# A change to a kernel

A Trainium2 kernel in raw Bass. Each change is traced through the code before it is run; then its result is given, and at the end why.

## The inputs

From the reference program:

~~~python
D_MODEL = 1024
BATCH = 1
SEQ = 256
DEPTH = 2
GRID_W = 64
CTX_LEN = 256
N_MIXERS = 3
EXPAND = 2
D_INNER = EXPAND * D_MODEL
NORM_EPS = 1e-6
RWKV_HEAD = 64
RWKV_HEADS = D_INNER // RWKV_HEAD
RWKV_DECAY_LORA = 64
RWKV_ICLR_LORA = 64
RWKV_VRES_LORA = 32
RWKV_N_MU = 6
RWKV_GN_EPS = 64e-5
HYENA_EMB = 33
HYENA_FILTER_WIDTH = 64
HYENA_SIN_W = 1.0
HYENA_FAST_DECAY = 0.3
HYENA_SLOW_DECAY = 1.5
HYENA_TARGET = 1e-2
HGRN_KEY = 128
HGRN_HEADS = D_INNER // HGRN_KEY
HGRN_VAL = D_INNER // HGRN_HEADS
HGRN_CHUNK = 32
D_MIX = D_MODEL
CHUNK = 128
A_GROUPS = 4
A_WIDTH = D_MIX // 4
A_HEAD = A_WIDTH // A_GROUPS
B_GROUPS = 4
B_WIDTH = D_MIX // 4
CONV_W = 3
C_HEADS = 4
C_WIDTH = D_MIX // 2
C_HEAD = C_WIDTH // C_HEADS
ROPE_BASE = 10000.0
D_PROJ = 2 * A_WIDTH + 3 * B_WIDTH + 4 * C_WIDTH
D_FF = 2816
MACARON = 0.5
EPS = 1e-6
_drawn_inputs = setup_inputs
def setup_inputs(seed=0):
    out = dict(first_inputs(seed))
    for name, value in second_inputs(seed + 1).items():
        if name != "x":
            out[name + "_2"] = value
    return out
def setup_inputs(seed=0):
    import zlib
    import numpy as np
    out = dict(_drawn_inputs(seed))
    spreads = {}
    factors = {'l0_a0': 3.077, 'l0_ln_b': 6.067}
    for name, (base, spread) in spreads.items():
        noise = np.random.default_rng([zlib.crc32(name.encode()), seed]).standard_normal(out[name].shape)
        drawn = base * np.exp(spread * noise) if base else spread * noise
        out[name] = jnp.asarray(drawn.astype(out[name].dtype))
    for name, factor in factors.items():
        out[name] = (out[name] * factor).astype(out[name].dtype)
    return out
~~~

## The kernel

This version passes the check below. Parts that the changes do not touch are left out, as marked.

~~~python
from contextlib import ExitStack
import numpy as np
import concourse.bass as bass
from concourse import mybir
ALU = mybir.AluOpType
ACT = mybir.ActivationFunctionType
AX = mybir.AxisListType
F32 = mybir.dt.float32
F32R = mybir.dt.float32r
P = 128
D = 1024
KT = D // P
S = 256
# ... lines 14 to 23 left out
CH = 64
AW = 256
CW = 512
CHEADS = 4
# ... lines 28 to 49 left out
class Ring:
    def __init__(self, ph, buf):
        self.ph, self.buf, self.pieces = ph, buf, []
        self.counts = [0] * SLOTS
    def load(self, sp, parts, free):
# ... lines 55 to 58 left out
        for dst, src in parts(self.buf[:, slot, :]):
            sp.dma_start(dst, src).then_inc(self.ph[f"panel_landed_{slot}"], 16)
# ... lines 61 to 67 left out
class Program:
    def __init__(self, nc, ctx, a, out):
# ... lines 70 to 73 left out
        self.psum = ctx.enter_context(nc.psum_tensor("psum", [P, 8, WIDE], F32))
# ... lines 75 to 79 left out
        self.half = sb("half", 16)
# ... lines 81 to 98 left out
    def load_start(self):
        nc = self.nc
        with self.phase() as ph:
# ... lines 102 to 107 left out
            def _(dve):
                dve.memset(self.half[:, :], -0.5).then_inc(ph["constants_set"], 1)
# ... lines 110 to 118 left out
    def norm_dve_stats(self, ph, dve, x, n=NT):
# ... lines 120 to 124 left out
    def norm_pool(self, ph, pool, n=NT):
        pool.wait_ge(ph["mean_square"], 1)
        pool.tensor_tensor(self.rstd[:, 0:n], self.ms[:, 0:n], self.half[:, 0:n], ALU.pow).then_inc(ph["rstd_ready"], 1)
    def norm_dve_scale(self, ph, dve, x, n=NT):
# ... lines 129 to 131 left out
    def norm_pe(self, ph, pe, bank=4):
# ... lines 133 to 138 left out
    def norm_act(self, ph, act, scale, bias=None, bank=4, at=0):
# ... lines 140 to 144 left out
    def norm_dve_turn(self, ph, dve, scale, bias=None, bank=4, at=0):
        for k in range(KT):
            if k // 2 % 2 == 1:
                dve.wait_ge(ph["turned"], (k // 2 + 1) * 2)
                src = self.psum[:, bank + k // 2, k % 2 * S:(k % 2 + 1) * S]
                if bias is None:
                    ins = dve.tensor_scalar(self.hT[:, k, at:at + S], src, scale[:, k:k + 1], None, ALU.mult)
                else:
                    ins = dve.tensor_scalar(self.hT[:, k, at:at + S], src, scale[:, k:k + 1], bias[:, k:k + 1], ALU.mult, ALU.add)
# ... lines 154 to 157 left out
    def mixer(self, l):
        a, psum, hT, ident = self.a, self.psum, self.hT, self.ident
# ... lines 160 to 162 left out
        with ExitStack() as ctx:
# ... lines 164 to 183 left out
            with self.phase() as ph:
                ring = Ring(ph, self.ring)
                @ph.block.sync
                def _(sp):
                    for i, (c, w) in enumerate(zip(order, width)):
                        def parts(slot):
                            yield (slot.rearrange("p (k n) -> p k n", n=WIDE)[:, :, 0:w],
                                   a["w_in_2"][bass.ds(l, 1)].rearrange(kp, p=P)[:, :, c:c + w])
                        ring.load(sp, parts, (ph["proj_ready"], [2, 4, 6, 8][i - SLOTS] if i >= SLOTS else 0))
                    for i in range(2):
                        def parts(slot):
                            yield (slot.rearrange("p (k n) -> p k n", n=D),
# ... lines 196 to 198 left out
                def _(act):
                    with self.nc.allow_non_contiguous_dma(reason="small vectors"):
# ... lines 201 to 211 left out
                        for dst, src in loads:
                            act.dma_start(dst, src).then_inc(ph["small_in"], 16)
# ... lines 214 to 217 left out
                    for t in range(NT):
                        act.wait_ge(ph["proj_ready"], 5 + t)
                        act.activation(v[:, t, :], psum[:, t, :], ACT.Copy).then_inc(ph["v_ready"], 1)
# ... lines 221 to 231 left out
                def _(pool):
# ... lines 233 to 235 left out
                    for n, (var_in, out_sem, cnt) in enumerate(((ph["var_a"], ph["rs_a"], 8), (ph["var_c"], ph["rs_c"], 8))):
                        pool.wait_ge(var_in, 1)
                        pool.tensor_tensor(rs[:, 8 * n:8 * n + 8], var[:, 8 * n:8 * n + 8], self.half[:, 0:8], ALU.pow).then_inc(out_sem, 1)
                @ph.block.vector
                def _(dve):
# ... lines 241 to 246 left out
                    dve.tensor_tensor(wsT[:, :, :], psum[:, 7, :].rearrange("p (g t) -> p g t", g=4),
                                      causal[:, :].unsqueeze(1).to_broadcast([P, 4, P]), ALU.mult).then_inc(ph["ws_ready"], 1)
                    for i in range(2):
                        for t in range(NT):
                            n = 2 * i + t
                            dve.wait_ge(ph["proj_ready"], n + 1)
                            src = psum[:, n, :].rearrange("p (h d) -> p h d", h=CHEADS)
# ... lines 254 to 256 left out
                            dve.tensor_tensor(m1v, src, rope[:, i, 0, t, :].unsqueeze(1).to_broadcast([P, CHEADS, P]), ALU.mult).then_inc(ph["rope_parts"], 1)
                            for o in (0, HEAD):
                                dve.tensor_tensor(m2v[:, :, o:o + HEAD], src[:, :, HEAD - o:P - o],
                                                  rope[:, i, 1, t, o:o + HEAD].unsqueeze(1).to_broadcast([P, CHEADS, HEAD]), ALU.mult).then_inc(ph["rope_parts"], 1)
# ... lines 261 to 263 left out
                    dve.tensor_tensor(kz[:, :].rearrange("p (h d) -> p h d", h=CHEADS), qk[:, 1, 0, :].rearrange("p (h d) -> p h d", h=CHEADS),
                                      zeta[:, :].unsqueeze(2).to_broadcast([P, CHEADS, P]), ALU.mult).then_inc(ph["kz_ready"], 1)
# ... lines 266 to 279 left out
                    dve.tensor_tensor(va[:, :, :], va[:, :, :], gain_a[:, :].unsqueeze(1).to_broadcast([P, NT, AW]), ALU.mult).then_inc(ph["va_normed"], 1)
# ... lines 281 to 328 left out
                def _(pe):
# ... lines 330 to 333 left out
                    def by_token(i, bank, c0=0, n=WIDE, at=0, one=False):
                        w = panel(i)
                        for t in range(NT):
                            dst = psum[:, bank, at + t * n:at + (t + 1) * n] if one else psum[:, bank + t, :]
                            for k in range(KT):
                                mm = pe.matmul(dst, hT[:, k, t * P:(t + 1) * P], w[:, k, c0:c0 + n], start=(k == 0), stop=(k == KT - 1))
# ... lines 340 to 364 left out
                    pe.wait_ge(ph["v_ready"], 2)
# ... lines 366 to 393 left out
                    for t in range(NT):
                        for h in range(CHEADS):
                            hs = slice(h * P, (h + 1) * P)
                            mm = pe.matmul(psum[:, 2 + t, hs], pT[:, t, h, :], v[:, t, hs], start=True, stop=(t == 0))
                            if t:
                                mm = pe.matmul(psum[:, 2 + t, hs], qx[:, h, :], kv[:, hs], start=False, stop=True)
# ... lines 400 to 426 left out
    def finish(self, normed=True):
        x, a = self.x, self.a
        with ExitStack() as ctx:
            gain = ctx.enter_context(self.nc.sbuf_tensor([P, D], F32))
            with self.phase() as ph:
                @ph.block.sync
                def _(sp):
                    if normed:
                        sp.dma_start(gain[:, :], a["final_norm_2"].partition_broadcast(P)).then_inc(ph["gain_in"], 16)
                    for t in range(NT):
                        if normed:
                            sp.wait_ge(ph["y_ready"], t + 1)
# ... lines 439 to 446 left out
                def _(dve):
# ... lines 448 to 450 left out
                    for t in range(NT):
                        dve.scalar_tensor_tensor(out=self.xn[:, t, :], in0=x[:, t, :], scalar=self.rstd[:, t:t + 1], in1=gain[:, :],
                                                 op0=ALU.mult, op1=ALU.mult).then_inc(ph["y_ready"], 1)
    def ffn(self, l, norm, wg, wu, wd):
        a, psum = self.a, self.psum
# ... lines 456 to 459 left out
        with ExitStack() as ctx:
# ... lines 461 to 465 left out
            with self.phase() as ph:
                ring = Ring(ph, self.ring)
                @ph.block.sync
                def _(sp):
                    for j in range(panels):
                        def parts(slot):
                            slot = slot.rearrange("p (k n) -> p k n", n=WIDE)
                            for w, o in ((wg, 0), (wu, S)):
                                yield slot[:, :, o:o + S], a[w][bass.ds(l, 1)].rearrange(kp, p=P)[:, :, j * S:(j + 1) * S]
                        ring.load(sp, parts, (ph["w_split"], per * (j - SLOTS + 1)))
                    for q, f0 in enumerate(range(0, FT, per)):
                        n = min(per, FT - f0)
                        def parts(slot):
                            yield (slot[:, 0:n * D].rearrange("p (k n) -> p k n", n=D),
# ... lines 480 to 546 left out
                def _(pe):
                    self.norm_pe(ph, pe)
                    for j in range(panels):
                        for q in range(per):
# ... lines 551 to 555 left out
                            for kk in range(2):
# ... lines 557 to 559 left out
                                for i in range(2):
                                    for o in (0, S):
                                        at = slice(o + i * P, o + (i + 1) * P)
# ... lines 563 to 566 left out
                    for f in range(FT):
# ... lines 568 to 572 left out
                        for t in range(NT):
                            for n in range(2):
                                ws = slice(n * WIDE, (n + 1) * WIDE)
# ... lines 576 to 610 left out
    def adaln(self, l, conds):
        a, psum = self.a, self.psum
        with ExitStack() as ctx:
# ... lines 614 to 616 left out
            with self.phase() as ph:
                ring = Ring(ph, self.ring)
                @ph.block.sync
                def _(sp):
                    for j in range(panels):
                        def parts(slot):
                            yield (slot.rearrange("p (k n) -> p k n", n=WIDE),
# ... lines 624 to 646 left out
                def _(dve):
# ... lines 648 to 660 left out
                    for n in range(2):
                        s = slice(n * WIDE, (n + 1) * WIDE)
# ... lines 663 to 679 left out
    def out_first(self, l, uT):
        a, psum = self.a, self.psum
        BUFS = 4
        with ExitStack() as ctx, self.phase() as ph:
# ... lines 684 to 688 left out
            def _(sp):
                for q in range(ET // 4):
                    def parts(slot):
                        yield (slot.rearrange("p (k n) -> p k n", n=D),
# ... lines 693 to 740 left out
    def rwkv_mixes(self, mix, lora, cols):
        a, psum, hT = self.a, self.psum, self.hT
        groups = [(0, "r", S), (1, "k", 2 * S), (2, "v", 2 * S), (3, "g", S), (4, "w", 2 * S), (5, "a", 2 * S)]
        with ExitStack() as ctx:
# ... lines 745 to 749 left out
            with self.phase() as ph:
# ... lines 751 to 754 left out
                def _(dve):
                    n = 0
                    def diff(dst, other, own):
                        nonlocal n
                        dve.tensor_tensor(dst, other, own, ALU.subtract).then_inc(ph["shifted"], 1)
                        n += 1
                    def edge(dst, own):
                        nonlocal n
                        dve.tensor_scalar(dst, own, -1.0, None, ALU.mult).then_inc(ph["shifted"], 1)
# ... lines 764 to 789 left out
                    for g, name, w in groups[4:] + groups[:4]:
                        dst = loras[name] if name in loras else mix[name]
                        if name == "a":
                            dve.wait_ge(ph["lora_ready"], 1)
                        for k in range(KT):
                            dve.scalar_tensor_tensor(out=dst[:, k, 0:w], in0=xx[:, k, 0:w], scalar=cols[:, g * KT + k:g * KT + k + 1],
# ... lines 796 to 810 left out
    def rwkv_room(self, sb):
        C, XC, BD = self.C, self.XC, self.BD
# ... lines 813 to 815 left out
        def carve(*shape):
            n = int(np.prod(shape))
            q = 0 if at[0] + n <= left[0] else 1
            if at[q] + n > left[q]:
                return sb(*shape)[(slice(None),) * (1 + len(shape))]
# ... lines 821 to 832 left out
        r.U = [self.hT[:, 2 * z:2 * z + 2, :].rearrange("p k (c n) -> p (k c) n", n=BD) for z in range(2)]
        r.T = [self.hT[:, 4 + 2 * z:6 + 2 * z, :].rearrange("p k (c n) -> p (k c) n", n=BD) for z in range(2)]
        r.R = [self.xn[:, z, :].rearrange("p (c n) -> p c n", n=BD) for z in range(2)]
# ... lines 836 to 839 left out
        r.bbd, r.kbd = [carve(C, BD) for _ in range(2)], [carve(C, BD) for _ in range(2)]
        r.B = r.bbd
        r.Vt = carve(C, BD)
        r.vbd = r.kbd[0]
        r.K, r.KK = carve(2 * S), carve(2 * S)
        r.L, r.sig, r.al, r.kd, r.E3 = ([carve(2 * S) for _ in range(2)] for _ in range(5))
        r.E1, r.E2 = r.L, r.sig
        r.kw, r.kn = self.xn[:, 1, 0:2 * S], self.xn[:, 1, 2 * S:4 * S]
        r.Rr, r.V, r.G, r.Gs, r.Gh, r.BV = (carve(S) for _ in range(6))
# ... lines 849 to 855 left out
    def rwkv_step(self, r, head, tail, mix, lora, prm, uT):
        a, psum, ident = self.a, self.psum, self.ident
        C, XC, BD = self.C, self.XC, self.BD
        DECAY = float(np.exp(-0.5))
        LEVELS = 5
        order = [list(range(XC, C)) + list(range(XC)), list(range(C - 1, XC - 1, -1)) + list(range(XC - 1, -1, -1))]
        heads = (slice(0, CH), slice(CH, P))
        doing_head, doing_tail = head is not None, tail is not None
# ... lines 864 to 868 left out
        def four(v, half):
            return v[:, 4 * half:4 * half + 4, :]
        def bank(b):
            return psum[:, b, :].rearrange("p (c n) -> p c n", n=BD)
        def chunks(v):
            return v.rearrange("p (c s) -> p c s", s=CH)
        with self.phase() as ph:
            def load_weights(sp):
                wv = a["l0_w_in"].rearrange("(k p) n -> p k n", p=P)
                for j in (1, 0, 3, 2):
                    sp.dma_start(r.w[:, :, j, :], wv[:, :, bass.ds(tail * P + j * E, P)]).then_inc(ph[f"w{j}_in"], 16)
                    if j == 2:
                        if doing_head:
                            sp.wait_ge(ph["u_made"], 4 * LEVELS)
                        sp.dma_start(r.w2, a["l0_w2"].rearrange("z r e -> (z r) e")[:, bass.ds(tail * P, P)]).then_inc(ph["lora_in"], 16)
                        sp.dma_start(r.a2, a["l0_a2"].rearrange("z r e -> (z r) e")[:, bass.ds(tail * P, P)]).then_inc(ph["lora_in"], 16)
            @ph.block.sync
            def _(sp):
                if doing_tail:
                    load_weights(sp)
                if doing_head:
                    sp.wait_ge(ph["u_out"], 1)
                    sp.dma_start(uT[:, bass.ds(head, 1), :].rearrange("p a s -> p (a s)"), r.uo).then_inc(ph["u_stored"], 16)
                    sp.wait_ge(ph["u_stored"], 16)
            @ph.block.tensor
            def _(pe):
                def project():
                    def whole(j, name, b, o, n):
                        for k in range(KT):
                            if k == 0:
                                pe.wait_ge(ph[f"w{j}_in"], 16)
                            mm = pe.matmul(psum[:, b, o:o + n], r.w[:, k, j, :], mix[name][:, k, 0:n], start=(k == 0), stop=(k == KT - 1))
                            if k == KT - 1:
                                mm.then_inc(ph["proj_ready"], 1)
                            if n == 2 * S or k % 2:
                                yield
                    def rank(what, z, b):
                        zs = slice(LORA * z, LORA * z + LORA)
                        pe.matmul(psum[:, b, :], {"w": r.w2, "a": r.a2}[what][zs, :], lora[what][zs, :], start=True, stop=True).then_inc(ph["lora_ready"], 1)
                    yield from whole(1, "k", 4, 0, 2 * S)
                    pe.wait_ge(ph["lora_in"], 32)
                    rank("w", 0, 7)
# ... lines 911 to 932 stand in the diff
                    rank("a", 1, 7)
                    yield
                    yield from value
                work = project() if doing_tail else iter(())
                if doing_head:
                    for z in range(2):
                        mm = pe.matmul(psum[:, 7, 0:S], self.same_head[:, :], r.prod[z], start=(z == 0), stop=(z == 1))
                    mm.then_inc(ph["bonus_made"], 1)
                    for j in range(4):
                        z, half = j // 2, j % 2
# ... lines 943 to 952 stand in the diff
                    for m in range(LEVELS):
                        for j in range(4):
                            z, half = j // 2, j % 2
                            pe.wait_ge(ph["b_ready"], j + 1)
                            pe.wait_ge(ph["u_level"], 4 * m + j + 1)
                            pe.wait_ge(ph["t_level"], 4 * m + j + 1)
                            for c in range(4):
                                cc = 4 * half + c
                                mm = pe.matmul(psum[:, j, c * BD:(c + 1) * BD], r.B[z][:, cc, :], r.U[z][:, cc, :], start=True, stop=True)
                            mm.then_inc(ph["r_made"], 1)
                        for j in range(4):
                            z, half = j // 2, j % 2
                            pe.wait_ge(ph["r_level"], 4 * m + j + 1)
                            for c in range(4):
                                cc = 4 * half + c
                                mm = pe.matmul(psum[:, 4 + j, c * BD:(c + 1) * BD], r.T[z][:, cc, :], r.R[z][:, cc, :], start=True, stop=True)
                            mm.then_inc(ph["u_made"], 1)
                        if m < LEVELS - 1:
                            for j in range(4):
                                z, half = j // 2, j % 2
                                pe.wait_ge(ph["u_level"], 4 * (m + 1) + j + 1)
# ... lines 974 to 980 stand in the diff
                            ak = r.ax[z][:, c, 1, :] if c < XC else r.akc[z][:, c - XC, :]
                            if n:
# ... lines 983 to 996 stand in the diff
                            if n < C - 1:
                                pe.matmul(psum[:, z, 2 * BD:3 * BD], r.btok[z][:, c, :], r.Us[z], start=True, stop=False)
                                pe.matmul(psum[:, z, 2 * BD:3 * BD], r.ktok[z][:, c, :], r.Vt[:, c, :], start=False, stop=True).then_inc(ph[f"state_made_{z}"], 1)
                        for z in range(2):
                            c = order[z][n]
                            if c < XC:
                                ys = psum[:, 2 + z, c * BD:(c + 1) * BD]
# ... lines 1004 to 1036 stand in the diff
                                if c % 4 == 3:
                                    mm.then_inc(ph["tok_turned"], 1)
                        pe.wait_ge(ph["ar_laid"], 7 * z + 7)
                        for c in range(C):
                            n = z * C + c
                            b = (0, 1, 6)[n % 3]
                            if n >= 3:
                                pe.wait_ge(ph["a_ready"], n - 2)
                            elif n == 0:
                                pe.wait_ge(ph["v_ready"], 3)
                                if doing_head:
                                    pe.wait_ge(ph["rooted"], 1)
                                    pe.wait_ge(ph["centred"], 1)
                            if c < XC:
                                ar = r.ar[z][:, c, :, :].rearrange("p q n -> p (q n)")
                                pe.matmul(psum[:, b, 0:2 * BD], r.bbd[z][:, c, :], ar, start=True, stop=True)
                                mm = pe.matmul(psum[:, b, 2 * BD:4 * BD], r.kbd[z][:, c, :], ar, start=True, stop=True)
                            else:
                                pe.matmul(psum[:, b, 0:BD], r.bbd[z][:, c, :], a_of(z, c), start=True, stop=True)
                                mm = pe.matmul(psum[:, b, 2 * BD:3 * BD], r.kbd[z][:, c, :], a_of(z, c), start=True, stop=True)
                            mm.then_inc(ph["a_made"], 1)
            @ph.block.scalar
            def _(act):
                def take():
                    act.wait_ge(ph["proj_ready"], 1)
                    act.activation(r.K, psum[:, 4, :], ACT.Copy).then_inc(ph["k_ready"], 1)
                    yield
                    act.wait_ge(ph["lora_ready"], 1)
                    act.wait_ge(ph["cur_ready"], 2)
                    act.activation(r.sig[0], psum[:, 7, :], ACT.Sigmoid, bias=col(W0)).then_inc(ph["sig_ready"], 1)
                    yield
                    act.wait_ge(ph["proj_ready"], 3)
                    if doing_head:
                        act.wait_ge(ph["gate_kept"], 1)
                    act.activation(r.Rr, psum[:, 5, 0:S], ACT.Copy).then_inc(ph["r_ready"], 1)
                    act.activation(r.G, psum[:, 5, S:2 * S], ACT.Copy).then_inc(ph["graw_ready"], 1)
                    act.activation(r.Gs, psum[:, 5, S:2 * S], ACT.Sigmoid).then_inc(ph["g_ready"], 1)
                    act.wait_ge(ph["lora_ready"], 2)
                    act.activation(r.al[0], psum[:, 7, :], ACT.Sigmoid, bias=col(A0)).then_inc(ph["sig_ready"], 1)
                    yield
# ... lines 1077 to 1080 left out
                    yield
                    act.wait_ge(ph["lora_ready"], 4)
                    act.activation(r.al[1], psum[:, 7, :], ACT.Sigmoid, bias=col(A0 + 1)).then_inc(ph["sig_ready"], 1)
                    yield
                work = take() if doing_tail else iter(())
                if doing_head:
                    for j in range(4):
                        act.wait_ge(ph["b_turned"], j + 1)
                        act.activation(four(r.B[j // 2], j % 2), bank(j), ACT.Copy).then_inc(ph["b_ready"], 1)
                    for m in range(LEVELS):
                        for j in range(4):
                            z, half = j // 2, j % 2
# ... lines 1093 to 1095 left out
                            act.activation(four(r.T[z], half), bank((4 if m == 0 else 0) + j), ACT.Copy).then_inc(ph["t_level"], 1)
                    for n in range(C):
# ... lines 1098 to 1107 left out
                        if n in (2, 3, 5, 6, 7):
                            next(work, None)
                for _ in work:
                    pass
                if doing_tail:
                    act.wait_ge(ph["proj_ready"], 4)
                    act.wait_ge(ph["zeroed"], 1)
                    for h in range(2):
                        act.activation(r.vbd[heads[h], :, h * CH:(h + 1) * CH], chunks(psum[heads[h], 6, :]), ACT.Copy).then_inc(ph["v_ready"], 1)
                    if doing_head:
                        act.wait_ge(ph["bonus_read"], 1)
                    act.activation(r.V, psum[:, 6, 0:S], ACT.Copy).then_inc(ph["v_ready"], 1)
# ... lines 1120 to 1124 left out
                        act.activation(r.E2[z], r.E2[z], ACT.Exp, scale=-DECAY).then_inc(ph["e_ready"], 1)
                    for q in range(2):
                        act.wait_ge(ph["v_turned"], q + 1)
                        act.activation(four(r.Vt, q), bank(4 + q), ACT.Copy).then_inc(ph["vt_ready"], 1)
                if doing_head:
                    act.wait_ge(ph["var_made"], 1)
                    act.activation(r.cen, psum[:, 1, 0:S], ACT.Sqrt, bias=self.gn_eps[:, 0:1]).then_inc(ph["rooted"], 1)
                if doing_tail:
                    for z in range(2):
                        for q in range(4):
                            act.wait_ge(ph["tok_turned"], 4 * z + q + 1)
                            act.activation(four((r.btok, r.ktok)[q // 2][z], q % 2), bank((4, 5, 7, 2)[q]), ACT.Copy).then_inc(ph["tok_ready"], 1)
            @ph.block.gpsimd
            def _(pool):
                if doing_head:
                    pool.tensor_tensor(r.Gh, r.G, r.Gs, ALU.mult).then_inc(ph["gate_kept"], 1)
                if not doing_tail:
                    return
                if doing_head:
                    pool.wait_ge(ph["r_made"], 4 * LEVELS)
                for t in r.bbd:
                    pool.memset(t[:, :, :], 0.0).then_inc(ph["zeroed"], 1)
                if not doing_head:
                    for t in (*r.kbd, r.ac[0], r.ac[1]):
                        pool.memset(t[:, :, :], 0.0).then_inc(ph["zeroed"], 1)
                    for t in (r.ar[0], r.ar[1]):
                        pool.memset(t[:, :, :, :], 0.0).then_inc(ph["zeroed"], 1)
                pool.wait_ge(ph["kk_weighted"], 1)
                pool.tensor_tensor(r.kn, r.kw, r.kw, ALU.mult).then_inc(ph["kk_squared"], 1)
                for z in range(2):
                    pool.wait_ge(ph["l_ready"], 2 * z + 2)
                    pool.tensor_tensor(r.E2[z], r.L[z], r.sig[z], ALU.subtract).then_inc(ph["lex_ready"], 1)
                    pool.wait_ge(ph["kd_scaled"], z + 1)
                    pool.tensor_tensor(r.kd[z], r.kd[z], r.K, ALU.mult).then_inc(ph["kd_ready"], 1)
                for z in range(2):
                    pool.wait_ge(ph["kk_ready"], 1)
                    if z:
                        pool.wait_ge(ph["bk_laid"], 4)
                    pool.tensor_tensor(r.al[z], r.al[z], r.KK, ALU.mult).then_inc(ph["b_vec"], 1)
                    pool.wait_ge(ph["e_ready"], 3 * z + 1)
# ... lines 1165 to 1176 stand in the diff
                            laid += 1
                pool.wait_ge(ph["bk_laid"], 8)
                for z in range(2):
                    pool.wait_ge(ph["r_ready"], 1)
                    if doing_head:
                        pool.wait_ge(ph["bonus_made"], 1)
                    pool.tensor_tensor(r.prod[z], r.kd[z][:, 0:S], r.Rr, ALU.mult).then_inc(ph["prod_raw"], 1)
                for z in range(2):
                    pool.wait_ge(ph["prod_raw"], z + 1)
                    pool.tensor_scalar(r.prod[z], r.prod[z], col(RK), None, ALU.mult).then_inc(ph["prod_ready"], 1)
            @ph.block.vector
            def _(dve):
                def prepare():
                    dve.tensor_copy(r.cur[:, 0:9], prm[:, 0:9, bass.ds(tail, 1)].rearrange("p j a -> p (j a)")).then_inc(ph["cur_ready"], 1)
                    dve.wait_ge(ph["cur_ready"], 1)
                    dve.tensor_scalar(r.cur[:, OMK:OMK + 1], r.cur[:, KA:KA + 1], -1.0, 1.0, ALU.mult, ALU.add).then_inc(ph["cur_ready"], 1)
                    dve.wait_ge(ph["cur_ready"], 2)
                    yield
                    dve.wait_ge(ph["k_ready"], 1)
                    dve.tensor_scalar(r.kw, r.K, col(KKW), None, ALU.mult).then_inc(ph["kk_weighted"], 1)
                    yield
                    dve.wait_ge(ph["kk_summed"], 1)
                    dve.tensor_scalar(r.KK, psum[:, 4, :], 1e-24, None, ALU.max).then_inc(ph["kk_floored"], 1)
                    yield
                    dve.wait_ge(ph["sig_ready"], 1)
                    self.decay_sums(ph, dve, r, 0)
                    yield
                    dve.wait_ge(ph["sig_ready"], 2)
                    dve.tensor_scalar(r.kd[0], r.al[0], col(KA), col(OMK), ALU.mult, ALU.add).then_inc(ph["kd_scaled"], 1)
                    dve.wait_ge(ph["kk_rooted"], 1)
                    dve.reciprocal(r.kn, r.KK).then_inc(ph["kk_inverse"], 1)
                    yield
                    dve.wait_ge(ph["kk_inverse"], 1)
                    dve.tensor_tensor(r.KK, r.kw, r.kn, ALU.mult).then_inc(ph["kk_ready"], 1)
                    dve.wait_ge(ph["sig_ready"], 3)
                    self.decay_sums(ph, dve, r, 1)
                    yield
                    dve.wait_ge(ph["sig_ready"], 4)
                    dve.tensor_scalar(r.kd[1], r.al[1], col(KA), col(OMK), ALU.mult, ALU.add).then_inc(ph["kd_scaled"], 1)
                    yield
# ... lines 1217 to 1233 stand in the diff
                            dve.wait_ge(ph["r_made"], 4 * m + j + 1)
                            dve.tensor_tensor(four(r.R[z], half), bank(j), self.level[:, z, m + 1, :].unsqueeze(1).to_broadcast([P, 4, BD]),
                                              ALU.mult).then_inc(ph["r_level"], 1)
                        for j in range(4):
                            z, half = j // 2, j % 2
                            dve.wait_ge(ph["u_made"], 4 * m + j + 1)
                            dve.tensor_tensor(four(r.U[z], half), bank(4 + j), four(r.U[z], half), ALU.add).then_inc(ph["u_level"], 1)
                    next(work, None)
                    for n in range(C):
                        for z in range(2):
                            dve.wait_ge(ph[f"u_made_{z}"], n + 1)
                            if n:
                                dve.wait_ge(ph[f"state_made_{z}"], n)
                                if order[z][n - 1] < XC:
                                    dve.wait_ge(ph[f"y_made_{z}"], n - XC)
                            dve.tensor_copy(r.Us[z], psum[:, z, BD:2 * BD]).then_inc(ph[f"u_{z}"], 1)
                        for z in range(2):
                            if n == C - 1:
                                continue
                            c = order[z][n]
                            dve.wait_ge(ph[f"state_made_{z}"], n + 1)
                            if c < XC:
                                dve.wait_ge(ph[f"y_made_{z}"], n - XC + 1)
                            if n == 0:
                                dve.tensor_scalar(r.St[z], psum[:, z, 2 * BD:3 * BD], r.D[:, z, c:c + 1], None, ALU.mult).then_inc(ph[f"state_{z}"], 1)
                            else:
                                dve.wait_ge(ph[f"ds_{z}"], n)
                                dve.scalar_tensor_tensor(out=r.St[z], in0=psum[:, z, 2 * BD:3 * BD], scalar=r.D[:, z, c:c + 1], in1=r.DS[z],
                                                         op0=ALU.mult, op1=ALU.add).then_inc(ph[f"state_{z}"], 1)
                        if n >= 3:
                            next(work, None)
                        if n == C - 1:
                            next(work, None)
                    for z in range(2):
                        dve.wait_ge(ph[f"y_made_{z}"], XC)
                    for h in range(2):
                        dve.tensor_copy(chunks(r.cen[heads[h], :]), bank(2)[heads[h], :, h * CH:(h + 1) * CH]).then_inc(ph["y_half"], 1)
                    for h in range(2):
                        dve.wait_ge(ph["y_half"], h + 1)
                        dve.tensor_tensor(chunks(r.y[heads[h], :]), bank(3)[heads[h], :, h * CH:(h + 1) * CH], chunks(r.cen[heads[h], :]), ALU.add).then_inc(ph["y_ready"], 1)
                for _ in work:
                    pass
                if doing_head:
                    dve.wait_ge(ph["mean_made"], 1)
                    dve.wait_ge(ph["y_ready"], 2)
# ... lines 1279 to 1281 left out
                if doing_tail:
                    dve.wait_ge(ph["kk_ready"], 1)
                    dve.wait_ge(ph["zeroed"], 2 if doing_head else 8)
                    for z in range(2):
                        dve.wait_ge(ph["e_ready"], 3 * z + 3)
                        for h in range(2):
                            hs, cs = heads[h], slice(h * CH, (h + 1) * CH)
                            for dst, o in ((r.ar[z][hs, :, 0, cs], 0), (r.ac[z][hs, :, cs], S)):
                                dve.scalar_tensor_tensor(out=dst, in0=chunks(r.KK[hs, o:o + S]), scalar=-1.0, in1=chunks(r.E2[z][hs, o:o + S]),
                                                         op0=ALU.mult, op1=ALU.mult).then_inc(ph["ar_laid"], 1)
                            dve.tensor_tensor(r.ar[z][hs, :, 1, cs], chunks(r.Rr[hs, :]), chunks(r.E1[z][hs, 0:S]), ALU.mult).then_inc(ph["ar_laid"], 1)
                        dve.tensor_copy(r.D[:, z, :], chunks(r.E1[z])[:, :, CH - 1 if z == 0 else 0]).then_inc(ph["ar_laid"], 1)
                    for z in range(2):
                        for c in range(C):
# ... lines 1296 to 1298 left out
                            dve.tensor_tensor(r.R[z][:, c, :], psum[:, b, 0:BD], self.strict[:, z, 1, :], ALU.mult).then_inc(ph["aab_ready"], 1)
# ... lines 1300 to 1304 left out
                        if z == 0 and doing_head:
                            self.rwkv_gate(ph, dve, r, head, uT)
                elif doing_head:
# ... lines 1308 to 1314 left out
    def rwkv_gate(self, ph, dve, r, head, uT):
# ... lines 1316 to 1324 left out
        dve.wait_ge(ph["bonus_read"], 1)
        dve.tensor_tensor(yn, yn, r.BV, ALU.add).then_inc(ph["gn_scaled"], 1)
# ... lines 1327 to 1329 left out
    def rwkv_layer(self):
        a = self.a
        self.C, self.XC, self.BD = 2 * S // CH, S // CH, 2 * CH
        self.adaln(0, 2)
        with ExitStack() as ctx:
            u_dram = self.nc.dram_tensor("u_scratch", [P, ET, S], F32, kind="Internal").ap()
            with ExitStack() as inner:
# ... lines 1337 to 1357 left out
                with ExitStack() as cst:
                    sb = self.scratch(cst)
                    self.strict, self.level, self.no_start = sb(2, 3, P), sb(2, 6, P), sb(S)
                    self.same_head, self.head_mean, self.gn_eps = sb(P), sb(P), sb(1)
                    room = self.rwkv_room(sb)
                    with self.phase() as ph:
                        @ph.block.sync
                        def _(sp):
                            for dst, name in ((self.strict[:, :, :, :], "k_strict"), (self.level[:, :, :, :], "k_level"), (self.no_start[:, :], "k_no_start"),
                                              (self.same_head[:, :], "k_same_head"), (self.head_mean[:, :], "k_head_mean")):
                                sp.dma_start(dst, a[name]).then_inc(ph["constants_in"], 16)
# ... lines 1369 to 1387 left out
        a, psum = self.a, self.psum
# ... lines 1389 to 1435 left out
    def hyena_tiles(self, i, U, h_hi, h_lo, hdn, prm, dft, idft, uT):
        a, psum, ident = self.a, self.psum, self.ident
        BUFS = 4
        with ExitStack() as ctx:
            sb = self.scratch(ctx)
            w_hi, w_lo = self.split_pair(ctx, BUFS, KT, P)
            cur = sb(U, 13)
            fw, win = [sb(2, P) for _ in range(2)], [sb(NT, P) for _ in range(2)]
            pad = [sb(3, S + 2) for _ in range(2)]
            gate, conv = [sb(S) for _ in range(2)], [sb(3, S) for _ in range(2)]
# ... lines 1446 to 1451 left out
            with self.phase() as ph:
                @ph.block.sync
                def _(sp):
                    wv = a["l1_w_in"].rearrange("(k p) n -> p k n", p=P)
                    for u in range(U):
                        ct = i * U + u
# ... lines 1458 to 1467 left out
                def _(pe):
                    def piece(u, j):
                        if u >= U:
# ... lines 1471 to 1482 left out
                    for u in range(U):
# ... lines 1484 to 1503 left out
                        for src, o in ((fsum, 0), (fdif, S)):
                            for t in range(NT):
                                mm = pe.matmul(psum[:, 7, o:o + S], src[:, t, :], dft[:, t, o:o + S], start=(t == 0), stop=(t == NT - 1))
# ... lines 1507 to 1521 left out
                def _(act):
                    def load(u):
                        if u >= U:
# ... lines 1525 to 1533 left out
                        act.activation(gate[d][:, :], psum[:, b + 1, S:2 * S], ACT.Silu).then_inc(ph["copied"], 1)
                    def round_piece(u, j):
                        if u >= U:
# ... lines 1537 to 1548 left out
                    for u in range(U):
# ... lines 1550 to 1569 left out
                def _(dve):
                    for u in range(U):
                        dve.tensor_copy(cur[:, u, :], prm[:, :, bass.ds(i * U + u, 1)].rearrange("p j a -> p (j a)")).then_inc(ph["cur_ready"], 1)
                    def rest_of_piece(u, j):
                        if u >= U:
# ... lines 1575 to 1577 left out
                    def convolve(u):
                        if u >= U:
# ... lines 1580 to 1599 left out
                    dve.wait_ge(ph["cur_ready"], U)
                    for u in range(U):
# ... lines 1602 to 1604 left out
                        dve.tensor_tensor(hw[:, :, :, :], psum[:, 4, :].rearrange("p (t b n) -> p t b n", t=NT, b=2),
                                          win[d][:, :, :].unsqueeze(2).to_broadcast([P, NT, 2, P]), ALU.mult).then_inc(ph["windowed"], 1)
# ... lines 1607 to 1620 left out
                        for m, o in ((m1, 0), (m2, S)):
                            dve.tensor_tensor(m[:, :, :], AB[:, :, :], psum[:, 7, o:o + S].unsqueeze(1).to_broadcast([P, 2, S]), ALU.mult).then_inc(ph["cd_read"], 1)
# ... lines 1623 to 1639 left out
                        dve.tensor_tensor(uT[:, bass.ds(i * U + u, 1), :].rearrange("p a s -> p (a s)"), long[:, :], gate[d][:, :], ALU.mult).then_inc(ph["tile_done"], 1)
                        rest_of_piece(u + 2, 3)
                    dve.wait_ge(ph["tile_done"], U)
    def hyena_layer(self):
        a = self.a
        U = 8
# ... lines 1646 to 1648 left out
        if True:
            with ExitStack() as inner:
# ... lines 1651 to 1677 left out
                with self.nc.Fori(0, ET // U) as i:
                    self.hyena_tiles(i, U, h_hi, h_lo, hdn, prm3, dft, idft, uT)
# ... lines 1680 to 1697 left out
def constants():
    f = np.float32
    pos = np.arange(S, dtype=f)
    half = P // 2
    inv = (f(10000.0) ** (-np.arange(half, dtype=f) / f(half))).astype(f)
# ... lines 1703 to 1711 left out
    j, h = t % CH, t // CH
    same = h[:, None] == h[None, :]
    before = np.stack([j[:, None] < j[None, :], j[:, None] > j[None, :]])
    upto = np.stack([j[:, None] <= j[None, :], j[:, None] >= j[None, :]])
    strict = np.stack([upto & same, before & same, upto & same], 2)
    level = np.stack([np.stack([b & same & (j[:, None] // m // 2 == j[None, :] // m // 2) & (j[:, None] // m != j[None, :] // m)
                                for m in (1, 2, 4, 8, 16, 32)]) for b in before])
    no_start = np.broadcast_to(np.arange(S) % CH != 0, (P, S))
# ... lines 1720 to 1727 left out
    return {
# ... lines 1729 to 1733 left out
        "k_level": level.transpose(2, 0, 1, 3).astype(f),
        "k_no_start": no_start.astype(f),
        "k_same_head": same.astype(f),
        "k_head_mean": (same / CH).astype(f),
# ... lines 1738 to 1750 left out
def kernel(**inputs):
    import concourse.bacc as bacc
    from concourse.bass_utils import run_bass_kernel_spmd
# ... lines 1754 to 1763 left out
~~~

## The check

Each version is built for the chip and then run in the instruction-level simulator with its race detector on. The run must end, and the outputs must be finite and agree with the reference within bounds. A version can fail by a data race, a semaphore race, a deadlock, NaN or inf, wrong values, a read of memory that it has not written, or a refusal by the build. The simulator fills memory that was never written with NaN and refuses most reads of bytes that still belong to an earlier tile.

## Change 1, to the kernel above

~~~diff
--- before.py
+++ after.py
@@ -911,22 +911,22 @@
                     yield
                     yield from whole(0, "r", 5, 0, S)
                     gate = whole(3, "g", 5, S, S)
-                    for _ in range(2):
-                        next(gate)
-                        yield
+                    yield from gate
                     pe.wait_ge(ph["k_ready"], 1)
                     pe.wait_ge(ph["kk_squared"], 1)
                     pe.matmul(psum[:, 4, :], self.same_head[:, :], r.kn, start=True, stop=True).then_inc(ph["kk_summed"], 1)
                     yield
-                    yield from gate
                     pe.wait_ge(ph["sig_ready"], 1)
                     rank("a", 0, 7)
                     yield
+                    value = whole(2, "v", 6, 0, 2 * S)
+                    for _ in range(2):
+                        next(value)
+                        yield
                     pe.wait_ge(ph["kk_floored"], 1)
                     rank("w", 1, 4)
                     yield
-                    value = whole(2, "v", 6, 0, 2 * S)
-                    for _ in range(4):
+                    for _ in range(2):
                         next(value)
                         yield
                     pe.wait_ge(ph["sig_ready"], 2)
@@ -943,10 +943,11 @@
                         for c in range(4):
                             mm = pe.transpose(psum[:, j, c * BD:(c + 1) * BD], r.R[z][:, 4 * half + c, :], ident[:, :])
                         mm.then_inc(ph["b_turned"], 1)
-                    pe.wait_ge(ph["bonus_read"], 1)
                     for j in range(4):
                         z, half = j // 2, j % 2
                         pe.wait_ge(ph["u_level"], j + 1)
+                        if j == 3:
+                            pe.wait_ge(ph["bonus_read"], 1)
                         for c in range(4):
                             mm = pe.transpose(psum[:, 4 + j, c * BD:(c + 1) * BD], r.U[z][:, 4 * half + c, :], ident[:, :])
                         mm.then_inc(ph["t_turned"], 1)
@@ -974,7 +975,7 @@
                                 for c in range(4):
                                     mm = pe.transpose(psum[:, j, c * BD:(c + 1) * BD], r.U[z][:, 4 * half + c, :], ident[:, :])
                                 mm.then_inc(ph["t_turned"], 1)
-                    pe.wait_ge(ph["u_level"], 4 * (LEVELS + 1))
+                    pe.wait_ge(ph["r_level"], 4 * LEVELS)
                     for n in range(C):
                         for z in range(2):
                             c = order[z][n]
@@ -983,14 +984,15 @@
                                 pe.wait_ge(ph[f"state_{z}"], n)
                                 pe.matmul(psum[:, z, 0:BD], a_of(z, c), r.St[z], start=True, stop=False)
                             pe.matmul(psum[:, z, 0:BD], ak, r.Vt[:, c, :], start=(n == 0), stop=True).then_inc(ph[f"rhs_made_{z}"], 1)
+                        if n == 0:
+                            pe.wait_ge(ph["u_level"], 4 * (LEVELS + 1))
                         next(work, None)
                         for z in range(2):
                             c = order[z][n]
                             pe.wait_ge(ph[f"rhs_{z}"], n + 1)
                             pe.matmul(psum[:, z, BD:2 * BD], r.U[z][:, c, :], r.Rs[z], start=True, stop=True).then_inc(ph[f"u_made_{z}"], 1)
                         next(work, None)
-                        if n < 6:
-                            next(work, None)
+                        next(work, None)
                         for z in range(2):
                             c = order[z][n]
                             pe.wait_ge(ph[f"u_{z}"], n + 1)
@@ -1004,33 +1006,33 @@
                                 pe.matmul(ys, r.St[z], r.ar[z][:, c, 1, :], start=True, stop=False)
                                 pe.matmul(ys, r.Us[z], r.ax[z][:, c, 0, :], start=False, stop=False)
                                 pe.matmul(ys, r.Vt[:, c, :], r.ax[z][:, c, 2, :], start=False, stop=True).then_inc(ph[f"y_made_{z}"], 1)
-                        if n < 6:
+                        if n < 5:
                             next(work, None)
                 for _ in work:
                     pass
+                if doing_head:
+                    pe.wait_ge(ph["y_ready"], 2)
+                    pe.matmul(psum[:, 0, 0:S], self.head_mean[:, :], r.y, start=True, stop=True).then_inc(ph["mean_made"], 1)
                 if doing_tail:
                     pe.wait_ge(ph["sig_ready"], 3)
                     pe.wait_ge(ph["g_ready"], 1)
-                    pe.wait_ge(ph["v_ready"], 3)
+                    pe.wait_ge(ph["v_ready"], 2)
                     for c in range(C):
                         mm = pe.transpose(psum[:, 4 + c // 4, (c % 4) * BD:(c % 4 + 1) * BD], r.vbd[:, c, :], ident[:, :])
                         if c % 4 == 3:
                             mm.then_inc(ph["v_turned"], 1)
                 if doing_head:
-                    pe.wait_ge(ph["y_ready"], 2)
-                    pe.matmul(psum[:, 0, 0:S], self.head_mean[:, :], r.y, start=True, stop=True).then_inc(ph["mean_made"], 1)
-                if doing_head:
                     pe.wait_ge(ph["squared"], 1)
                     pe.matmul(psum[:, 1, 0:S], self.head_mean[:, :], r.y, start=True, stop=True).then_inc(ph["var_made"], 1)
                 if doing_tail:
                     for z in range(2):
-                        pe.wait_ge(ph["bk_laid"], 4 * z + 4)
                         if z == 0:
                             pe.wait_ge(ph["vt_ready"], 2)
                             pe.wait_ge(ph["sig_ready"], 4)
                         else:
                             pe.wait_ge(ph["tok_ready"], 4)
                         for q, src in enumerate((r.bbd[z], r.kbd[z])):
+                            pe.wait_ge(ph["bk_laid"], 4 * z + 2 * q + 2)
                             for c in range(C):
                                 b = (4, 5, 7, 2)[2 * q + c // 4]
                                 mm = pe.transpose(psum[:, b, (c % 4) * BD:(c % 4 + 1) * BD], src[:, c, :], ident[:, :])
@@ -1165,12 +1167,13 @@
                     pool.wait_ge(ph["b_vec"], z + 1)
                     pool.wait_ge(ph["kd_ready"], z + 1)
                     if z == 0:
-                        pool.wait_ge(ph["v_turned"], 2)
                         pool.wait_ge(ph["zeroed"], 2 if doing_head else 8)
                     laid = 4 * z
-                    for h in range(2):
-                        hs, cs = heads[h], slice(h * CH, (h + 1) * CH)
-                        for dst, src in ((r.bbd[z], r.al[z]), (r.kbd[z], r.kd[z])):
+                    for dst, src in ((r.bbd[z], r.al[z]), (r.kbd[z], r.kd[z])):
+                        if laid == 2:
+                            pool.wait_ge(ph["v_turned"], 2)
+                        for h in range(2):
+                            hs, cs = heads[h], slice(h * CH, (h + 1) * CH)
                             if laid:
                                 pool.wait_ge(ph["bk_laid"], laid)
                             pool.tensor_tensor(dst[hs, :, cs], chunks(src[hs, :]), chunks(r.E3[z][hs, :]), ALU.mult).then_inc(ph["bk_laid"], 1)
@@ -1217,17 +1220,20 @@
                 work = prepare() if doing_tail else iter(())
                 if doing_head:
                     dve.tensor_copy(r.ln[:, :], prm[:, LNW:LNW + 2, bass.ds(head, 1)].rearrange("p j a -> p (j a)")).then_inc(ph["ln_ready"], 1)
-                    dve.wait_ge(ph["bonus_made"], 1)
-                    dve.tensor_tensor(r.BV, psum[:, 7, 0:S], r.V, ALU.mult).then_inc(ph["bonus_read"], 1)
-                    dve.wait_ge(ph["b_turned"], 4)
+                    def first_pair(j):
+                        z, half = j // 2, j % 2
+                        dve.tensor_tensor(four(r.U[z], half), four(r.R[z], half), self.level[:, z, 0, :].unsqueeze(1).to_broadcast([P, 4, BD]),
+                                          ALU.mult).then_inc(ph["first_pairs"], 1)
+                    first_pair(0)
                     for j in range(4):
-                        z, half = j // 2, j % 2
-                        us = four(r.U[z], half)
-                        dve.tensor_tensor(us, four(r.R[z], half), self.level[:, z, 0, :].unsqueeze(1).to_broadcast([P, 4, BD]), ALU.mult).then_inc(ph["first_pairs"], 1)
-                    for j in range(4):
+                        if j < 3:
+                            first_pair(j + 1)
                         us = four(r.U[j // 2], j % 2)
                         dve.wait_ge(ph["first_pairs"], j + 1)
                         dve.tensor_tensor(us, us, ident[:, :].unsqueeze(1).to_broadcast([P, 4, BD]), ALU.add).then_inc(ph["u_level"], 1)
+                        if j == 0:
+                            dve.wait_ge(ph["bonus_made"], 1)
+                            dve.tensor_tensor(r.BV, psum[:, 7, 0:S], r.V, ALU.mult).then_inc(ph["bonus_read"], 1)
                     for m in range(LEVELS):
                         for j in range(4):
                             z, half = j // 2, j % 2
~~~

### Trace

1. Hunks in order.
   - `project`: gate runs whole before `kk_summed`. Two value steps (bank 6) move ahead of the `kk_floored` wait and `rank("w", 1, 4)`.
   - First transposes: the `bonus_read` wait applies only at j == 3 (bank 7).
   - Scan entry: the wait becomes `r_level` 20, and `u_level` 24 comes after the first right-hand sides (banks 0, 1).
   - Filler `next(work)` calls are redistributed.
   - The mean matmul (bank 0) moves before the V transposes, whose `v_ready` wait drops from 3 to 2.
   - `bk_laid` is waited per q.
   - Pool: bbd's two halves come before kbd's, and `v_turned` is waited at laid == 2.
   - DVE: first pairs interleave with identity adds, BV moves after the first add, and the `b_turned` wait goes.

2. Generator steps. `whole` yields 8 times at n = 512 and 4 at n = 256. New steps: k 1–8, w0 9, r 10–13, gate 14–17, kk 18, a0 19, value 20–21, w1 22, value 23–24, a1 25, value 26–29. The nexts per trip are 4 for n = 0..4 and 3 for n = 5..7, which is 20 + 9 = 29. So w0 falls in n = 2, kk and a0 in n = 4, w1 in n = 5 and a1 in n = 6.

3. Can PE block on a value that needs a later PE instruction?
   - Step 18 (n = 4, after the u matmuls) waits `k_ready` and `kk_squared`. ACT copies K at its n = 2 from `proj_ready` 1 (step 8, n = 1). DVE makes `kk_weighted` at the end of its n = 3, from `state_made` 4, which PE issued in n = 3. Pool then squares.
   - Step 19 waits `sig_ready` 1: ACT's next at n = 3, from `lora_ready` 1 (step 9).
   - DVE at n = 4 waits `kk_summed` (step 18) and `state_made` 5. Both are issued in PE's n = 4, with only step 20's weight wait left in that trip.
   - Step 22 (n = 5) waits `kk_floored`, made at the end of DVE's n = 4.
   - Step 25 (n = 6) waits `sig_ready` 2: ACT at n = 5, from `proj_ready` 3 (step 17) and `lora_ready` 2 (step 19).
   - DVE's n = 7 needs `sig_ready` 4, from `lora_ready` 4 at step 25.
   No cycle appears. The insides of ACT's trips and lines 1077–1080 are left out.

4. Do the counts still name the right event? `proj_ready` goes k, r, gate, value = 1, 2, 3, 4. `lora_ready` goes w0, a0, w1, a1. Both orders are unchanged. Bank 4 is refilled for kk after `k_ready` and for w1 after `kk_floored`. Bank 7 is refilled for a0 after `sig_ready` 1 and for a1 after 2. Bank 6 holds value from n = 4, after `u_level` 24 freed it. The gate's start=True clears bits in bank 5, but r's group has already closed there; the Trainium skill's PSUM page says the data stay.

5. In the step without a head, could value's end now outrun pool's memset of `kbd[0]`, which is vbd, given that ACT waits only `zeroed` 1? All value matmuls follow PE's `pe.wait_ge(ph["kk_squared"], 1)`, and the last six follow `kk_floored`. The ordering that previously led from pool to `proj_ready` 4 still stands in the new order.

6. Removed `b_turned` wait: DVE now writes U while PE transposes R. U lies in hT and R in xn, so they are different bytes. R is first rewritten after `r_made` 1, whose matmul follows all the R transposes on PE and also waits `b_ready` 1. The TensorE page of the Trainium skill states that matmuls complete in program order. DVE's own adds wait `first_pairs` j + 1: after trip j = 0 two pairs are issued, after j = 2 four, and trip 3 waits for 4. Each add therefore has a semaphore behind its product.

7. Bonus in bank 7: PE writes it first. DVE reads it after `bonus_made`, while PE may write banks 0–3 and then 4. Bank 7's transpose sits behind `bonus_read`. Is that a cycle? PE needs `u_level` 1 for j = 0, and DVE gives it before waiting `bonus_made`, which PE posted before any of these waits. BV precedes the second add, so j = 1..3 are only delayed. ACT rewrites `r.V` only after `bonus_read`. Closed.

8. Earlier first right-hand sides: PE writes banks 0 and 1 at `r_level` 20. Last users of those banks: DVE's R products, counted 4 per m over m = 0..4, so 20 covers them all. ACT's T copies from bank j for m = 1..4 precede `r_made` of the same level, which waits `t_level` 4m + j + 1. DVE may still read banks 4–7, which are different banks. The first project matmul into bank 4, and the use of U, come after `pe.wait_ge(ph["u_level"], 4 * (LEVELS + 1))`. DVE reaches 24 without needing any right-hand side.

9. ACT can now write `r.Rs` while the last U matmuls read T and R. Could they share bytes? T and U between them take hT rows 0–7, and R takes xn rows 0 and 1. The definition of Rs is among lines left out, so an alias cannot be excluded from print; none is shown. `kw` and `kn` do lie over `R[1]`, but DVE writes kw only after its own waits for `u_made` 20, and kn follows kw.

10. Mean matmul moved up: it waits `y_ready` 2, posted after DVE's copies of both Us, so bank 0's last reader is done. ACT's read of the right-hand side precedes the u matmul through `rhs_0`. Does `y_ready` need `v_turned`? DVE's path to it uses `y_made` and the prepare steps, whose inputs are sig and kk values; none comes from the V transposes. The V transposes write banks 4 and 5 while DVE reads bank 0. The variance in bank 1 follows `squared`, which needs only the mean.

11. `v_ready` 2: increments 1 and 2 are the two vbd halves, all that the transposes read of ACT's copies; the third is r.V from bank 6. Bank 6 is overwritten first at the a_made stage with n = 2, and n = 0 there waits `v_ready` 3 in front. Banks 4 and 5 are still guarded by `sig_ready` 3 and `g_ready`.

12. Pool layout, z = 0: laid 0 and 1 are bbd, then `v_turned` 2, then 2 and 3 are kbd. bbd does not share bytes with vbd, so writing it early is safe: `zeroed` is waited, and in a head step the memset itself follows `r_made` 20. z = 1: laid 4..7, each waiting the preceding count. PE's waits are 2, 4, 6, 8, matching bbd[0], kbd[0], bbd[1], kbd[1]. Every pool write waits the previous one, so the counts prove completion. Pool's bbd part needs nothing from PE's later work, and its kbd part needs only `v_turned`, posted before PE waits `bk_laid`. Token banks remain guarded by `vt_ready` 2, `sig_ready` 4, `y_ready` 2 and, for z = 1, `tok_ready` 4.

13. No new operand, space or dtype appears, and arithmetic is unchanged apart from order between independent results. The riskiest new access is the first right-hand side in banks 0 and 1 while the last level is unfinished, closed by `pe.wait_ge(ph["r_level"], 4 * LEVELS)` with the later `u_level` wait. The remaining uncertainty is the unseen placement of Rs. The forecast is a pass.

Verdict before the run: it passes the check (chance of passing: 88 in 100).

### Result

The version passed the check.

## Why change 1 passed

A near version failed with a data race:

~~~text
PsumBankConflict: PSUM bank conflict (core 0): PE WRITE(psum) and the earlier DVE READ(psum) both use PSUM bank 4, partitions 0-31, and nothing orders them: the earlier instruction is DVE instruction #226 and engine PE is only synchronized with DVE instructions through #225.
Prior Instruction I-2111 : DVE TensorTensor wait:S[s4]>=17 out=[dt.float32@hT_set:[[4096, 128], [1, 512]]] in=[dt.float32@psum_set+2048:[[4096, 128], [1, 512]], dt.float32@hT_set:[[4096, 128], [1, 512]]] op=AluOpType.add  update:S[s10]++1
[cut]
~~~

From that version to this one:

~~~diff
--- before.py
+++ after.py
@@ -985,10 +985,10 @@
                                 pe.matmul(psum[:, z, 0:BD], a_of(z, c), r.St[z], start=True, stop=False)
                             pe.matmul(psum[:, z, 0:BD], ak, r.Vt[:, c, :], start=(n == 0), stop=True).then_inc(ph[f"rhs_made_{z}"], 1)
+                        if n == 0:
+                            pe.wait_ge(ph["u_level"], 4 * (LEVELS + 1))
                         next(work, None)
                         for z in range(2):
                             c = order[z][n]
                             pe.wait_ge(ph[f"rhs_{z}"], n + 1)
-                            if n == 0 and z == 0:
-                                pe.wait_ge(ph["u_level"], 4 * (LEVELS + 1))
                             pe.matmul(psum[:, z, BD:2 * BD], r.U[z][:, c, :], r.Rs[z], start=True, stop=True).then_inc(ph[f"u_made_{z}"], 1)
                         next(work, None)
~~~

The riskiest edit lowers the scan's entry wait from `u_level` 24 to `r_level` 20. That is enough for the first right-hand sides, because the R products were the last reads of banks 0 and 1. DVE may still be adding from banks 4 to 7. The first `next(work, None)` of trip n = 0 runs the first step of `whole(1, "k", 4, 0, 2 * S)`, a matmul into bank 4. The line that keeps this right is `pe.wait_ge(ph["u_level"], 4 * (LEVELS + 1))` under `if n == 0:`, placed before that `next`.

The near version held the same wait only after that `next`, in front of the first use of `r.U`. Its message names PE writing bank 4 against a DVE add that reads `psum_set+2048`, which is 4 × 512 and so bank 4. That add waits for 17, which is 4·4 + 0 + 1: level m = 4, j = 0. PE was synchronized through #225, likely the last R product, one short of #226.

The deciding rule is the Trainium skill's PSUM page: two engines touching one bank and quadrant at once raise `PSUM_COLLISION`, so they need a semaphore between them. The message applies the same rule. The old kernel waited for `u_level` 24 before the whole scan.

On a chip. No chip run of this version is shown, and a pass in the simulator leaves that open.

The trace in hindsight. The forecast was right. Step 8 decided it: the project matmul into bank 4 and the use of U both come after the `u_level` 24 wait, which the near version's run bears out.

Step 3's phrase "with only step 20's weight wait left in that trip" holds only once both are issued. After step 18, trip n = 4 still waits for `sig_ready` 1 and for `u_0` and `u_1` at 5. Its conclusion stands, since DVE makes those copies before it waits for `kk_summed`.

Step 9 opens with a false premise: the copy into `r.Rs` needs the first right-hand side, whose matmul stands behind the last U matmuls on PE, and matmuls complete in program order, so those reads of T and R are over by then. Only DVE's last adds into U can still be running.

Step 9 also rested on the left-out placement of Rs, and step 3 on left-out ACT lines. The pass settles both for the simulator: no race or deadlock was reported.

To carry over. When an entry wait is weakened for the first instructions of a loop, check every interleaved filler before the moved wait, bank by bank, and not only the instruction whose operand the wait visibly guards.
